# A change to a kernel

A Trainium2 kernel in raw Bass. Each change is traced through the code before it is run; then its result is given, and at the end why.

## The inputs

From the reference program:

~~~python
D_MODEL = 1024
BATCH = 1
SEQ = 512
DEPTH = 1
GRID_W = 64
CTX_LEN = 256
D_MIX = D_MODEL
RET_DIM = 64
RET_WIDTH = D_MIX // 2
RET_HEADS = RET_WIDTH // RET_DIM
RWKV_DIM = 64
RWKV_WIDTH = D_MIX - RET_WIDTH
RWKV_HEADS = RWKV_WIDTH // RWKV_DIM
DECAY_LORA = 64
ICLR_LORA = 64
GATE_LORA = 128
CHUNK = 128
CONV_W = 3
N_EXPERTS = 16
EC_CAPACITY = 2
D_EXPERT = D_MODEL
ROPE_BASE = 10000.0
NORM_EPS = 1e-6
RWKV_GN_EPS = 64e-5
RET_COLS = 5 * RET_WIDTH
RWKV_SPLITS = (RWKV_WIDTH, RWKV_WIDTH, RWKV_WIDTH, DECAY_LORA, DECAY_LORA, ICLR_LORA, GATE_LORA, GATE_LORA)
RWKV_COLS = sum(RWKV_SPLITS)
D_IN = RET_COLS + RWKV_COLS
DEPTH_2 = 2
N_MIXERS = 3
HEAD_DIM = 64
EPS = 1e-6
NEG_INF = -1e30
A_HEADS = D_MODEL // HEAD_DIM
A_WINDOWS = (128, 512, 2048)
A_DILATIONS = (1, 4, 16)
A_GROUPS = len(A_WINDOWS)
ROPE_THETA = 500000.0
ROPE_DIMS = HEAD_DIM // 4
B_CONV_WIDTH = 3
C_Q_HEADS = D_MODEL // HEAD_DIM
C_KV_HEADS = 4
C_THETA = 10000.0
Q_BLOCK = 128
D_FF = 4 * D_MODEL
def setup_inputs(seed=0):
    out = dict(first_inputs(seed))
    for name, value in second_inputs(seed + 1).items():
        if name != "x":
            out[name + "_2"] = value
    return out
def setup_inputs(seed=0):
    import zlib
    import numpy as np
    out = dict(_drawn_inputs(seed))
    spreads = {}
    factors = {'rwkv_lnx_b': 8.0,
     'norm1_2': 2.787,
     'a_q_gain_2': 8.0,
     'a_k_gain_2': 8.0,
     'norm2_2': 3.792}
    for name, (base, spread) in spreads.items():
        noise = np.random.default_rng([zlib.crc32(name.encode()), seed]).standard_normal(out[name].shape)
        drawn = base * np.exp(spread * noise) if base else spread * noise
        out[name] = __import__('jax').numpy.asarray(drawn.astype(out[name].dtype))
    for name, factor in factors.items():
        out[name] = (out[name] * factor).astype(out[name].dtype)
    return out
~~~

## The kernel

This version passes the check below. Parts that the changes do not touch are left out, as marked.

~~~python
from contextlib import ExitStack
import numpy as np
import concourse.bass as bass
from concourse import mybir
F32 = mybir.dt.float32
F32R = mybir.dt.float32r
U32 = mybir.dt.uint32
ALU = mybir.AluOpType
ACT = mybir.ActivationFunctionType
AX = mybir.AxisListType.X
P = 128
D = 1024
# ... lines 13 to 16 left out
NT = T // P
NTC = TC // P
HD = 64
CH = 64
# ... lines 21 to 43 left out
        self.sem, self.n = sem, 0
    def link(self, eng, ins):
        self.n += 1
        ins.then_inc(self.sem, 1)
        eng.wait_ge(self.sem, self.n)
    def mark(self, ins):
        self.n += 1
        ins.then_inc(self.sem, 1)
    def settle(self, eng):
        eng.wait_ge(self.sem, self.n)
# ... lines 54 to 58 left out
        self.slot, self.before = [], []
# ... lines 60 to 88 left out
    def add_matrix(self, w, rows, c0, c1, split=True, n_slot=SLOTS):
# ... lines 90 to 181 left out
    heads = np.arange(RET_H)
# ... lines 183 to 214 left out
    rows = [[("c", 8, a["c"]), ("c_ctx", 8, a["c_ctx"]), ("b_mod", 48, a["b_mod"]), ("gains", 32, a["norm_gains"])],
            [], []]
# ... lines 217 to 236 left out
    sem, st = g.sem, g.stream
# ... lines 238 to 250 left out
    rooted = sem("pre_mix_root_ready")
# ... lines 252 to 257 left out
    step = Tally(sem("front_steps"))
    rows = param_rows(a)
    g.col = {}
    for n, group in enumerate(rows):
        at = 0
        for name, k, _ in group:
# ... lines 264 to 275 left out
        ms, rt, rs = (sb("pre_mix_" + n, [P, n_tile]) for n in ("ms", "rt", "rs"))
        params = tmp.enter_context(nc.psum_tensor("param_cols", [P, 3, P], F32))
        part = [tmp.enter_context(nc.psum_tensor(f"mod_part{i}", [66, P], F32)) for i in range(2)]
        mod_acc = [tmp.enter_context(nc.psum_tensor(f"mod_acc{i}", [P, n_panel, 2], F32)) for i in range(2)]
        acc = [tmp.enter_context(nc.psum_tensor(f"pre_mix_t{i}", [P, T], F32)) for i in range(3)]
# ... lines 281 to 373 left out
            def keep(n):
                dve.wait_ge(st.used, p0 + n + 1)
                for h in halves:
                    last = V.tensor_copy(mod_rows[h, n, :], part[n % 2][h, :])
                last.then_inc(kept, 1)
# ... lines 379 to 411 left out
class TokenNorm:
    def __init__(self, nc, g, tmp, name, x, banks, gain, permuted, out=None, shift=None, hi=None, lo=None, xn=None, junk=None):
        sb = lambda n, s: tmp.enter_context(nc.sbuf_tensor(name + n, s, F32))
        self.nc, self.g, self.x, self.banks, self.gain, self.shift = nc, g, x, banks, gain, shift
# ... lines 416 to 420 left out
        self.rooted = g.sem(name + "_root_ready")
# ... lines 422 to 425 left out
        self.step = Tally(g.sem(name + "_steps"))
        self.junk = sb("_sq", [P, 2, D]) if junk is None else junk
        self.xn = sb("_xn", [P, NT, 2, D // 2]) if xn is None else xn
        self.ms, self.rt, self.rs = (sb(n, [P, NT]) for n in ("_ms", "_rt", "_rs"))
# ... lines 430 to 441 left out
    def scale(self, dve, j):
        c = self.rs[:, j:j + 1]
        dve.wait_ge(self.rooted, j + 1)
        self.step.link(dve, self.nc.vector.reciprocal(c, self.rt[:, j:j + 1]))
        halves = self.x[:, j].rearrange("p (c t) -> p c t", c=2)
        self.nc.vector.tensor_scalar(self.xn[:, j], halves, c, None, ALU.mult).then_inc(self.scaled, 1)
# ... lines 448 to 464 left out
    def lower(self, dve, k):
# ... lines 466 to 469 left out
        else:
            dve.wait_ge(self.rounded, k + 1)
            ins = self.nc.vector.scalar_tensor_tensor(self.lo[:, k], src, self.gain(k), self.hi[:, k].bitcast(F32), ALU.mult, ALU.subtract)
        ins.then_inc(self.written, 1)
class PostNorm:
    def __init__(self, nc, g, tmp, name, col, y, row, banks):
        sb = lambda n, s: tmp.enter_context(nc.sbuf_tensor(name + n, s, F32))
# ... lines 477 to 483 left out
        self.rooted = g.sem(name + "_root_ready")
        self.step = Tally(g.sem(name + "_steps"))
        self.diag = sb("_diag", [P, KD, P])
        self.junk = sb("_sq", [P, 2, 512])
        self.ms = sb("_ms", [P, NT, 2])
        self.rt, self.rs = (sb(n, [P, NT]) for n in ("_rt", "_rs"))
# ... lines 490 to 532 left out
    sem, st = g.sem, g.stream
# ... lines 534 to 536 left out
    emptied = sem("ret_banks_emptied")
    gated = sem("ret_gates_emptied")
    tables_loaded = sem("ret_tables_loaded")
    step = Tally(sem("ret_rope_steps"))
    with ExitStack() as tmp, nc.Block() as block:
        acc = [tmp.enter_context(nc.psum_tensor(f"ret_in{i}", [P, 512], F32)) for i in range(8)]
        prod = [tmp.enter_context(nc.sbuf_tensor(f"ret_rope{i}", [P, NT, RET_H, 32], F32)) for i in range(2)]
# ... lines 544 to 573 left out
        def rotate(dve, x):
            v = x[:, :, :].rearrange("p t (h d) -> p t h d", d=HD)
            x1, x2 = v[:, :, :, 0:32], v[:, :, :, 32:64]
            cos, sin = (rope[:, i].unsqueeze(2).to_broadcast([P, NT, RET_H, 32]) for i in range(2))
            step.mark(nc.vector.tensor_tensor(prod[0][:], x1, sin, ALU.mult))
            step.mark(nc.vector.tensor_tensor(prod[1][:], x2, sin, ALU.mult))
            step.settle(dve)
            step.mark(nc.vector.tensor_tensor(x1, x1, cos, ALU.mult))
            step.mark(nc.vector.tensor_tensor(x2, x2, cos, ALU.mult))
            step.settle(dve)
            step.mark(nc.vector.tensor_tensor(x1, x1, prod[1][:], ALU.subtract))
            step.mark(nc.vector.tensor_tensor(x2, x2, prod[0][:], ALU.add))
            step.settle(dve)
# ... lines 587 to 612 left out
def retention_states(nc, g, q_tok, k_tok, v_tok, qT, kT, S, fade, hop):
    sem = g.sem
# ... lines 615 to 618 left out
    step = Tally(sem("ret_state_steps"))
    n_chunk = NTC + NT
    jobs = [(x, hp) for hp in range(4) for x in "qk"]
    with ExitStack() as tmp, nc.Block() as block:
        vd = [tmp.enter_context(nc.sbuf_tensor(f"ret_vd{i}", [P, RET_H, 2, HD], F32)) for i in range(3)]
        acc = [tmp.enter_context(nc.psum_tensor(f"ret_t{i}", [P, 4, P], F32)) for i in range(2)]
# ... lines 625 to 657 left out
        def _(dve):
            V = nc.vector
            far = hop[:].unsqueeze(2).to_broadcast([P, 4, HD])
            def scale(c):
                if c >= 3:
                    dve.wait_ge(summed, c - 2)
                src = v_tok[:, c, :].rearrange("p (h v) -> p h v", v=HD)
                for d in range(2):
                    last = V.tensor_tensor(vd[c % 3][:, :, d], src, fade[:, d].unsqueeze(2).to_broadcast([P, RET_H, HD]), ALU.mult)
                last.then_inc(scaled, 1)
# ... lines 668 to 685 left out
def retention(nc, g, qT, kT, v_tok, gates, S, near, reach, latT):
    sem = g.sem
# ... lines 688 to 695 left out
    rooted = sem("ret_root_ready")
    normed = sem("ret_normed")
    step = Tally(sem("ret_norm_steps"))
    head = lambda e: slice(HD * e, HD * (e + 1))
    tile = lambda t: slice(P * t, P * (t + 1))
    with ExitStack() as tmp, nc.Block() as block:
        dec = [tmp.enter_context(nc.sbuf_tensor(f"ret_dec{e}", [P, NT, 2, P], F32)) for e in range(2)]
        qd = tmp.enter_context(nc.sbuf_tensor("ret_qd", [P, 2, T], F32))
        sq = tmp.enter_context(nc.sbuf_tensor("ret_sq", [P, 2, T], F32))
        rt = tmp.enter_context(nc.sbuf_tensor("ret_rt", [P, 2, T], F32))
        sc = [tmp.enter_context(nc.psum_tensor(f"ret_s{e}", [P, NT, P], F32)) for e in range(2)]
        y = [tmp.enter_context(nc.psum_tensor(f"ret_y{i}", [P, 2, 2, 2, P], F32)) for i in range(2)]
        ms = tmp.enter_context(nc.psum_tensor("ret_ms", [P, 2, T], F32))
# ... lines 709 to 770 left out
        def _(dve):
# ... lines 772 to 784 left out
            def mean(hp):
# ... lines 786 to 789 left out
            def norm(hp):
                dve.wait_ge(rooted, hp + 1)
                both = [gates[:, 4 * d + hp, :] for d in range(2)]
                scale = rt[:].rearrange("p b (i d t) -> p b i d t", i=2, d=2)
# ... lines 794 to 815 left out
def conv(nc, dve, step, g, idx, out, parts, n=P):
# ... lines 817 to 828 left out
def rwkv_project(nc, g, hT, low, rkv, loads, prep_of):
    sem, st = g.sem, g.stream
    p0 = st.taken
    lat, ctx = slice(TC, TA), slice(0, TC)
    step = Tally(sem("rw_conv_steps"))
# ... lines 834 to 839 left out
    with ExitStack() as tmp, nc.Block() as block:
        acc = [tmp.enter_context(nc.psum_tensor(f"rw_in{i}", [P, T], F32)) for i in range(6)]
        prep_banks = [tmp.enter_context(nc.psum_tensor(f"rw0_p{i}", [P, T], F32)) for i in range(2)]
# ... lines 843 to 945 left out
class RwkvPrep:
    def __init__(self, nc, g, hp, f, low, par, restart, temps, banks):
        nm = f"rw{hp}_"
        self.nc, self.g, self.hp, self.f, self.low, self.par, self.restart = nc, g, hp, f, low, par, restart
# ... lines 950 to 964 left out
        self.step = Tally(g.sem(nm + "prep_steps"))
# ... lines 966 to 969 left out
        self.sq = temp(6)
# ... lines 971 to 1011 left out
        self.nc.scalar.activation(self.sq, self.sq, ACT.Exp, scale=-0.5).then_inc(self.root_done, 1)
# ... lines 1013 to 1023 left out
        self.nc.scalar.activation(e1, e0, ACT.Exp, scale=DECAY).then_inc(self.exps_out, 1)
        self.nc.scalar.activation(e2, e2, ACT.Exp, scale=-DECAY).then_inc(self.exps_out, 1)
        act.wait_ge(self.exps_out, 4 * d + 2)
        self.nc.scalar.activation(e0, e0, ACT.Exp, scale=-DECAY).then_inc(self.exps_out, 1)
# ... lines 1028 to 1036 left out
        V = self.nc.vector
# ... lines 1038 to 1040 left out
        V = self.nc.vector
# ... lines 1042 to 1046 left out
        V, sg, (e0, e1, e2) = self.nc.vector, self.sg[d], self.ex[d]
# ... lines 1048 to 1058 left out
        V, f = self.nc.vector, self.f
# ... lines 1060 to 1064 left out
        V = self.nc.vector
# ... lines 1066 to 1073 left out
        V, f, (e0, e1, e2) = self.nc.vector, self.f, self.ex[d]
# ... lines 1075 to 1079 left out
    def carries(self, dve, d):
        V, f = self.nc.vector, self.f
        NB = TA // CH
        dve.wait_ge(self.exps_out, 4 * d + 1)
        self.step.link(dve, V.tensor_tensor(f.pe[:, d], f.pc[:, d], f.pn[:, d], ALU.mult))
        for s0, s1, n0 in ((0, NB - 1, 1),) if d == 0 else ((1, NBC, 0), (NBC + 1, NB, NBC), (0, 1, NB - 1)):
# ... lines 1086 to 1088 left out
class RwkvOut:
    def __init__(self, nc, g, hp, f, low, par, latT, banks):
        nm = f"rwo{hp}_"
        self.nc, self.g, self.hp, self.f, self.low, self.par, self.latT, self.banks = nc, g, hp, f, low, par, latT, banks
# ... lines 1093 to 1100 left out
        self.rooted = g.sem(nm + "rooted")
        self.gated = g.sem(nm + "gates")
        self.step = Tally(g.sem(nm + "steps"))
        self.y, self.sq = f.Y, f.R
# ... lines 1105 to 1136 left out
    def variance(self, dve):
        for d in range(2):
            dve.wait_ge(self.square_summed, d + 1)
            self.nc.vector.tensor_scalar(self.sq[:, d], self.banks[1][d][:], 1.0 / HD, GN_EPS, ALU.mult, ALU.add).then_inc(self.vared, 1)
    def finish(self, dve):
        V, y, step = self.nc.vector, self.y, self.step
        for d in range(2):
            dve.wait_ge(self.rooted, d + 1)
# ... lines 1145 to 1151 left out
class ModPanels:
    def __init__(self, nc, g, hp, rows, banks):
        nm = f"rwm{hp}_"
        self.nc, self.g, self.hp, self.rows = nc, g, hp, rows
# ... lines 1156 to 1159 left out
        self.step = Tally(g.sem(nm + "steps"))
        self.halves = (slice(0, 2), slice(64, 66))
        self.part = banks[0][0:66].rearrange("r (n c) -> r n c", n=self.n_panel)
# ... lines 1163 to 1172 left out
    def keep(self, act):
        act.wait_ge(self.g.stream.used, self.p0 + self.n_panel)
        for h in self.halves:
            last = self.nc.scalar.copy(self.rows[h], self.part[h])
        last.then_inc(self.kept, 1)
# ... lines 1178 to 1183 left out
    def add(self, dve):
        V, g, hp, step = self.nc.vector, self.g, self.hp, self.step
# ... lines 1186 to 1190 left out
        gains = lambda i: g.cols[:, g.col["gains"] + i * KD:g.col["gains"] + (i + 1) * KD]
# ... lines 1192 to 1194 left out
        elif hp in (0, 3):
            step.mark(V.tensor_tensor(g.post[:, hp // 3], g.mod[:, c0:c0 + KD, 0], gains(1 + 2 * (hp // 3)), ALU.mult))
def rwkv_scan(nc, g, hp, f, tri, prep_of, out_of):
    sem = g.sem
    nm = f"rws{hp}_"
    NB, NL = TA // CH, T // CH
    LV = 5
    pe_done = [sem(nm + f"pe_jobs{d}") for d in range(2)]
    dve_done = [sem(nm + f"dve_jobs{d}") for d in range(2)]
    act_done = [sem(nm + f"act_jobs{d}") for d in range(2)]
# ... lines 1205 to 1210 stand in the diff
    pe_jobs = ["SB", "SK", "SR", "KT", "M0", "BT", "AKV", "T1", "M1", "N1", "T2", "M2", "N2", "T3", "M3", "N3", "T4", "AT", "N4",
               "XA", "XV", "ZA", "ZV", "YA", "YV", "G", "H", "RP"] + states + ["Y"]
    dve_jobs = ["SB", "SK", "SR", "MT", "M1", "N1", "M2", "N2", "M3", "N3", "N4", "YA", "YV", "G", "H", "RP"] + ["S0"] + states
# ... lines 1214 to 1220 stand in the diff
        at = 0
        def carve(slots):
            nonlocal at
# ... lines 1224 to 1236 stand in the diff
        prep = prep_of([prep_banks] * 4) if prep_of else None
        out = out_of([prep_banks] * 3) if out_of else None
        mods = ModPanels(nc, g, hp, f.Y[0:66, 1].rearrange("r (n c) -> r n c", c=P), prep_banks)
        st, p0 = g.stream, g.stream.taken
        n_unit = KD * mods.n_panel
        turns = [("SB", 0), ("SK", 0), ("SB", 1), ("SK", 1), ("SR", 0), ("KT", 0), ("SR", 1), ("KT", 1), ("V", 0)]
        turns += [(job, d) for job in pe_jobs[4:] for d in range(2)]
        region = {turn: i % 3 for i, turn in enumerate(turns)}
        head = lambda h: slice(HD * h, HD * (h + 1))
        chunk = lambda s: slice(CH * s, CH * (s + 1))
        part = lambda d, name, b, n=NB // 2: bank[region[name, d]][b][:, 0:n * CH].rearrange("p (s t) -> p s t", t=CH)
# ... lines 1248 to 1259 left out
        def _(pe):
            mm = nc.tensor.matmul
            dve = lambda d, job: pe.wait_ge(dve_done[d], dve_jobs.index(job) + 1)
            act = lambda d, job: pe.wait_ge(act_done[d], act_jobs.index(job) + 1)
# ... lines 1264 to 1282 left out
            def run(name, d):
# ... lines 1284 to 1361 left out
                elif name == "H":
                    dve(d, "YV")
                    for h, s in both_heads(NB // 2):
                        dst = cell(d, name, h, s, NB // 2)
                        mm(dst, Bt[d][head(h), s], XV[d][head(h), s], start=True, stop=False)
                        last = mm(dst, Kt[d][head(h), s], Vt[head(h), s], start=False, stop=True)
                elif name == "RP":
                    dve(d, "G")
                    for h, s in both_heads(NL // 2):
                        last = mm(cell(d, name, h, s, NL // 2), XA[d][head(h), NBC + s], RB[d][head(h), s], start=True, stop=True)
                elif name[0] == "S":
                    n = int(name[1:])
# ... lines 1374 to 1381 stand in the diff
                    for h, s in both_heads(NL // 2):
                        dst = cell(d, name, h, s, NL // 2)
                        mm(dst, XV[d][head(h), NBC + s], RB[d][head(h), s], start=True, stop=False)
                        mm(dst, Vt[head(h), NBC + s], RK[d][head(h), s], start=False, stop=False)
                        last = mm(dst, S[d][head(h), NBC + s], Rp[d][head(h), s], start=False, stop=True)
                last.then_inc(pe_done[d], 1)
# ... lines 1388 to 1436 left out
        def _(dve):
            V = nc.vector
            mask = lambda i, d, n: tri[:, i, d].unsqueeze(1).to_broadcast([P, n, CH])
            def run(name, d):
                own = lambda job: dve.wait_ge(dve_done[d], dve_jobs.index(job) + 1)
                if name == "MT":
                    own("SB")
                    step.link(dve, V.tensor_tensor(MT[d], AT[d][:], mask(2, d, NB), ALU.mult))
                    two = tri[:, 8, 0].unsqueeze(1).to_broadcast([P, NB, CH])
                    V.tensor_tensor(MT[d], MT[d], two, ALU.add).then_inc(dve_done[d], 1)
                    return
                if name == "S0":
                    own("H")
                    a, b = order[d][0], order[d][1]
                    V.tensor_copy(S[d][:, b], H[d][:, a]).then_inc(dve_done[d], 1)
                    return
                dve.wait_ge(pe_done[d], pe_jobs.index(name) + 1)
# ... lines 1454 to 1459 left out
                elif name[0] in "MN":
                    lv = int(name[1])
                    buf = M if name[0] == "M" else MT
                    own(f"{name[0]}{lv - 1}" if lv > 1 else "MT")
                    for b, c in enumerate(halves):
                        last = V.tensor_tensor(buf[d][:, c], buf[d][:, c], part(d, name, b), ALU.add)
                elif name in ("YA", "YV"):
                    buf = XA if name == "YA" else XV
                    for b, c in enumerate(halves):
                        last = V.tensor_tensor(buf[d][:, c], buf[d][:, c], part(d, name, b), ALU.add)
# ... lines 1470 to 1476 stand in the diff
                        last = V.tensor_tensor(H[d][:, c], part(d, name, b), carry, ALU.mult)
                elif name == "RP":
                    for b, c in enumerate(half_lat):
                        r = f.R[:, d, c.start * CH:c.stop * CH].rearrange("p (s t) -> p s t", t=CH)
                        last = V.tensor_tensor(Rp[d][:, c], part(d, name, b, NL // 2), r, ALU.add)
# ... lines 1482 to 1490 stand in the diff
                    run(job, d)
                if prep and job == "MT":
# ... lines 1493 to 1500 left out
                elif prep and job == "N2":
                    dve.wait_ge(pe_done[0], pe_jobs.index("BT") + 1)
# ... lines 1503 to 1506 left out
                elif prep and job == "N4":
                    dve.wait_ge(pe_done[1], pe_jobs.index("BT") + 1)
# ... lines 1509 to 1518 left out
        def _(act):
            def run(name, d):
                act.wait_ge(pe_done[d], pe_jobs.index(name) + 1)
# ... lines 1522 to 1539 left out
            for job in act_jobs[1:]:
# ... lines 1541 to 1548 left out
                elif prep and job == "T2":
                    prep.exps(act, 0)
                elif prep and job == "AT":
                    prep.exps(act, 1)
                if out and job == "XV":
# ... lines 1554 to 1561 stand in the diff
            for lv in range(1, LV + 1):
                for d in range(2):
                    if lv == 1:
                        pool.wait_ge(dve_done[d], dve_jobs.index("SB") + 1)
                    if lv >= 3:
                        pool.wait_ge(pe_done[d], pe_jobs.index(f"T{lv - 2}") + 1)
                    nc.gpsimd.tensor_tensor(E[lv % 2][d][:], AT[d][:], tri[:, 2 + lv, d].unsqueeze(1).to_broadcast([P, NB, CH]),
                                            ALU.mult).then_inc(pool_done[d], 1)
                if prep and lv == 4:
                    pool.wait_ge(pe_done[0], pe_jobs.index("KT") + 1)
                    prep.scale_keys(pool, 0)
            if prep:
                pool.wait_ge(pe_done[0], pe_jobs.index("AT") + 1)
                prep.scale_normed(pool, 0)
                pool.wait_ge(pe_done[1], pe_jobs.index("AT") + 1)
                prep.scale_keys(pool, 1)
                prep.scale_normed(pool, 1)
def rwkv_out(nc, g, hp, f, low, par, latT):
    st = g.stream
    with ExitStack() as tmp, nc.Block() as block:
        acc = [tmp.enter_context(nc.psum_tensor(f"rwo{hp}_p{i}", [P, T], F32)) for i in range(6)]
        out = RwkvOut(nc, g, hp, f, low, par, latT, [acc[2 * i:2 * i + 2] for i in range(3)])
# ... lines 1584 to 1605 left out
def project_rows(nc, g, name, part, x, norm_of, x_after=None, xn=None, junk=None, begun=None):
# ... lines 1607 to 1613 left out
        acc = list(begun or [])
        acc += [tmp.enter_context(nc.psum_tensor(f"{name}_o{i}", [P, WIDE], F32)) for i in range(len(acc), 2 * NT)]
        acc = [b if len(b.shape) == 2 else b[:].rearrange("p j t -> p (j t)") for b in acc]
# ... lines 1617 to 1679 left out
        acc = [tmp.enter_context(nc.psum_tensor(f"{name}_o{i}", [P, WIDE], F32)) for i in range(2 * NT)]
# ... lines 1681 to 1755 left out
def router(nc, g, h2T, w_r, pick, tokrow, tokcol, xsT, selT, h2, sel):
    sem = g.sem
# ... lines 1758 to 1773 left out
    step = Tally(sem("router_steps"))
    rounds = CAP // 8
    with ExitStack() as tmp, nc.Block() as block:
        sb = lambda n, s, dt=F32: tmp.enter_context(nc.sbuf_tensor("router_" + n, s, dt))
# ... lines 1778 to 1780 left out
        rows = sb("logit_rows", [E_N, T])
# ... lines 1782 to 1785 left out
        bank = [tmp.enter_context(nc.psum_tensor(f"router_b{i}", [P, 512], F32)) for i in range(8)]
        logit, turn, both = bank[0], bank[1], bank[2:4]
# ... lines 1788 to 1908 left out
    at = expert_order().index
# ... lines 1910 to 1917 left out
def experts(nc, g, xsT, ye, selT, h2, sel):
    sem, st = g.sem, g.stream
# ... lines 1920 to 1932 left out
    with ExitStack() as tmp, nc.Block() as block:
# ... lines 1934 to 1936 left out
        acc = [[tmp.enter_context(nc.psum_tensor(f"moe_gu{i}{h}", [P, 512], F32)) for h in range(2)] for i in range(2)]
        turn = [tmp.enter_context(nc.psum_tensor(f"moe_t{i}", [P, 4, P], F32)) for i in range(2)]
# ... lines 1939 to 1950 left out
        def _(pe):
            last_turned = -1
            def early(t, i):
# ... lines 1954 to 1961 left out
                bank = turn[n % 2][:].rearrange("p k t -> p (k t)")
# ... lines 1963 to 2041 left out
        def _(dve):
# ... lines 2043 to 2049 left out
            def keep(t):
                for i, (first, n) in enumerate(steps[t]):
                    u = int(counts[t]) + i
                    bank = turn[n % 2][:].rearrange("p k t -> p (k t)")
                    dve.wait_ge(stepped, u + 1)
                    if first is None:
                        nc.vector.tensor_copy(xsT[:, n, 512:1024], bank).then_inc(step_kept, 1)
                        continue
                    part = xsT[:, n, 0:512]
                    if first == 0:
                        dve.wait_ge(st.used, gate_up_done(E_N // 2 - 1))
                        nc.vector.tensor_copy(part, bank).then_inc(step_kept, 1)
                    else:
                        dve.wait_ge(step_kept, u - 7)
                        nc.vector.tensor_tensor(part, part, bank, ALU.add).then_inc(step_kept, 1)
# ... lines 2065 to 2080 left out
        acc = [tmp.enter_context(nc.psum_tensor(f"moe_s{i}", [P, 512], F32)) for i in range(4)]
# ... lines 2082 to 2134 left out
GH = 8
HALF = GH * HD
N_GROUP = 6
PER_GROUP = 6 * NT
N_SLOT = N_GROUP * PER_GROUP
LAST_TURN = N_SLOT - 4
# ... lines 2141 to 2150 left out
def dilated(nc, g, f, groups, acc, spill, tables, restore, moves, num, md, o_tok, o_hi, o_lo):
    sem, st = g.sem, g.stream
    p0 = st.taken
    filled = sem("a_filled")
    emptied = sem("a_emptied")
    meaned = sem("a_mean_ready")
# ... lines 2157 to 2162 stand in the diff
    masked = sem("a_masked")
    maxed = sem("a_max_ready")
# ... lines 2165 to 2170 left out
    out_ready = sem("a_out_ready")
# ... lines 2172 to 2174 left out
    step = Tally(sem("a_steps"))
    spilled, restored, num_moved, md_moved = spill[1], restore[2], moves[0][2], moves[1][2]
    moved = 8 * len(moves)
# ... lines 2178 to 2180 left out
    flat = lambda x: x.rearrange("p j t -> p (j t)")
# ... lines 2182 to 2184 left out
        n, hp, i, s = units[u]
        return range(2 * i, 2 * i + 2) if is_near(n) else range(NT)
    with ExitStack() as tmp, nc.Block() as block:
# ... lines 2188 to 2198 left out
        def _(sp):
# ... lines 2200 to 2208 left out
            sp.wait_ge(out_ready, 1)
# ... lines 2210 to 2212 left out
            sp.wait_ge(q_turned, 4 * N_GROUP)
            sp.wait_ge(k_turned, 4 * N_GROUP)
# ... lines 2215 to 2217 left out
        def _(pe):
            w = None
            tp_free, pv_free = None, None
            def project(m):
# ... lines 2222 to 2226 left out
                if r == 0 and part:
                    pe.wait_ge(emptied, NT * (part - 1) + j + 1)
# ... lines 2229 to 2240 left out
            def turn_in(n, hp):
                nonlocal tp_free, pv_free
# ... lines 2243 to 2248 stand in the diff
                    last = nc.tensor.transpose(tp[:, j], f.q[:, j, c], g.ident[:])
                last.then_inc(q_turned, 1)
# ... lines 2251 to 2303 left out
            def turn_out(c):
                nonlocal tp_free
                if c == 0:
                    pe.wait_ge(out_ready, 1)
# ... lines 2308 to 2312 left out
            def turn_last(c):
                pe.wait_ge(out_ready, 2 + c)
# ... lines 2315 to 2345 left out
        def _(act):
            def empty(m):
# ... lines 2348 to 2357 left out
                        act.wait_ge(applied, 2 * (group_units[n - 2][-1] + 1))
                if j + 1 < NT:
# ... lines 2360 to 2365 stand in the diff
                nc.scalar.activation(f.rt[:, i % 2], f.ms[:, i % 2], ACT.Sqrt).then_inc(rooted, 1)
            def write_q(n, hp):
                act.wait_ge(q_turned, 4 * n + hp + 1)
                if is_near(n):
                    nc.scalar.copy(f.qT[:, hp, 0:HALO], flat(tp[:])[:, T - HALO:T])
                nc.scalar.copy(f.qT[:, hp, HALO:HALO + T], flat(tp[:])).then_inc(q_written, 1)
# ... lines 2372 to 2379 left out
            def copy(u, e):
                n = 2 * u + e
                act.wait_ge(turned, n + 1)
                if n >= 2:
                    act.wait_ge(applied, n - 1)
                nc.scalar.copy(f.pT[e][:], tp[:]).then_inc(copied, 1)
# ... lines 2386 to 2388 left out
            def round_out(half, c):
                act.wait_ge(o_turned, 4 * half + c + 1)
                nc.scalar.copy(o_hi[half][:, c], flat((sc[c % 2] if half else tp)[:])).then_inc(o_rounded, 1)
# ... lines 2392 to 2429 left out
        def _(dve):
            V = nc.vector
            def write_k(n, hp):
                dve.wait_ge(k_turned, 4 * n + hp + 1)
                V.tensor_copy(f.kT[:, hp, :], k_bank).then_inc(k_written, 1)
            def maxima(u, e):
# ... lines 2436 to 2443 left out
                m = groups[n].mask[:, js[0]:js[-1] + 1] if is_near(n) else groups[n].mask.unsqueeze(1).to_broadcast([P, NT, P])
                V.tensor_tensor(x, by_query(n, sc[e][:]), m, ALU.add).then_inc(masked, 1)
                dve.wait_ge(masked, k + 1)
                V.tensor_reduce(groups[n].md[:, js[0]:js[-1] + 1, 0, h], x, AX, ALU.max, negate=True).then_inc(maxed, 1)
            by_pair = lambda x: x.rearrange("p j e d -> p e j d")
# ... lines 2449 to 2490 stand in the diff
                dve.wait_ge(exped, 2 * (group_units[2][-1] + 1))
                step.link(dve, V.tensor_tensor(top[:], low[:, 0], low[:, 1], ALU.min))
# ... lines 2493 to 2504 left out
            def first_sum():
                step.link(dve, V.tensor_tensor(num[:, 0], num[:, 0], num[:, 1], ALU.add))
                V.tensor_tensor(o_tok.rearrange("p j (h d) -> p j h d", d=HD), num[:, 0], num[:, 2], ALU.add).then_inc(out_ready, 1)
                dve.wait_ge(out_ready, 1)
            def pair_shift():
                dve.wait_ge(num_moved, 2 * moved)
                dve.wait_ge(md_moved, 2 * moved)
# ... lines 2512 to 2542 left out
            def keep_last(hp):
# ... lines 2544 to 2549 left out
                V.tensor_tensor(out, num[:, 0, :, h], num[:, 2, :, h], ALU.add).then_inc(out_ready, 1)
            def reduce_out(half, c):
                dve.wait_ge(o_rounded, 4 * half + c + 1)
# ... lines 2553 to 2562 stand in the diff
                            keep(n, hp)
                        else:
                            keep_last(hp)
# ... lines 2566 to 2575 stand in the diff
                    first_weights()
                for i in range(3):
# ... lines 2578 to 2601 left out
def norm_slots(i):
    first = PER_GROUP * (i // 2) + 8 * (i % 2 + 1)
    return (first, first + 1, first + 2) if i == 2 * N_GROUP - 1 else (first, first + 2, first + 4)
# ... lines 2605 to 2614 left out
def mlp(nc, g, nm, yT, x, norm_of=None, store=None):
    sem, st = g.sem, g.stream
# ... lines 2617 to 2624 left out
    emptied = sem(nm + "_emptied")
# ... lines 2626 to 2631 left out
        acc = [tmp.enter_context(nc.psum_tensor(f"{nm}_o{i}", [P, WIDE], F32)) for i in range(NT)]
# ... lines 2633 to 2732 left out
def gated_conv(nc, g, yT, z_hi, z_lo):
    sem, st = g.sem, g.stream
    p0 = st.taken
    emptied = sem("gc_emptied")
    copied = sem("gc_b_c_copied")
    rounded = sem("gc_rounded")
    step = Tally(sem("gc_steps"))
# ... lines 2740 to 2745 left out
        acc = [[tmp.enter_context(nc.psum_tensor(f"gc_o{s}{i}", [P, T], F32)) for i in range(2)] for s in range(3)]
# ... lines 2747 to 2815 left out
def program(nc, a, out):
    with ExitStack() as ctx:
        g = Buffers()
        g.sb = lambda n, s, dt=F32: ctx.enter_context(nc.sbuf_tensor(n, s, dt))
        g.sb_in = lambda stack, n, s, dt=F32: stack.enter_context(nc.sbuf_tensor(n, s, dt))
        g.passing = []
        def sem(name):
            g.passing.append(nc.alloc_semaphore(name=name))
            return g.passing[-1]
# ... lines 2825 to 2832 left out
        g.sem = sem
        lasting = lambda n: ctx.enter_context(nc.semaphore(n))
        g.ident = g.sb("ident", [P, P])
# ... lines 2836 to 2844 left out
        num_moved, md_moved = lasting("near_sums_moved"), lasting("near_max_den_moved")
# ... lines 2846 to 2860 left out
        for hp in range(4):
# ... lines 2862 to 2899 left out
        with ExitStack() as first:
            latT = g.sb_in(first, "latT", [P, KD, T])
            lat_lo = g.twin("latT_lo", [P, KD, T], F32R)
            with ExitStack() as mix:
# ... lines 2904 to 2908 left out
                with ExitStack() as ret:
# ... lines 2910 to 2918 left out
                    with ExitStack() as tmp:
                        q_tok = g.sb_in(tmp, "ret_q", [P, NT, RET_W])
                        k_tok = g.sb_in(tmp, "ret_k", [P, NTC + NT, RET_W])
                        with ExitStack() as turns:
                            rope = g.sb_in(turns, "ret_rope_tab", [P, 2, NT, 32])
# ... lines 2924 to 2981 left out
            with ExitStack() as moe:
# ... lines 2983 to 3008 left out
                def normed(name, gain, layer, permuted):
# ... lines 3010 to 3019 left out
            with ExitStack() as att:
# ... lines 3021 to 3040 left out
                rope = g.sb_in(att, "a_rope", [P, 2, 2, NT, 8])
# ... lines 3042 to 3048 left out
                for j, lo, hi, first in ((0, 0, HALO, T - HALO), (0, HALO, P, 0), (1, 0, P, HALO), (2, 0, P, HALO + P), (3, 0, P, HALO + 2 * P)):
                    rows = slice(first // NT, (first + hi - lo) // NT)
                    moves += [(num[rows, 0].rearrange("p j h d -> p j (h d)"), near_num[lo:hi, j].rearrange("p h d -> p (h d)"), num_moved),
                              (md[rows, 0].rearrange("p j w h -> p j (w h)"), near_md[lo:hi, j].rearrange("p w h -> p (w h)"), md_moved)]
                groups = [Buffers() for _ in range(6)]
# ... lines 3054 to 3062 left out
                flat = num[:].rearrange("p g j h d -> p (g j h d)")
# ... lines 3064 to 3103 left out
~~~

## The check

Each version is built for the chip and then run in the instruction-level simulator with its race detector on. The run must end, and the outputs must be finite and agree with the reference within bounds. A version can fail by a data race, a semaphore race, a deadlock, NaN or inf, wrong values, a read of memory that it has not written, or a refusal by the build. The simulator fills memory that was never written with NaN and refuses most reads of bytes that still belong to an earlier tile.

## Change 1, to the kernel above

~~~diff
--- before.py
+++ after.py
@@ -1205,6 +1205,7 @@
     pool_done = [sem(nm + f"masks{d}") for d in range(2)]
     v_placed = sem(nm + "v_placed")
     v_turned = sem(nm + "v_turned")
+    zeroed = sem(nm + "other_heads_zeroed")
     step = Tally(sem(nm + "steps"))
     order = [list(range(NB)), list(range(NBC - 1, -1, -1)) + list(range(NB - 1, NBC - 1, -1))]
     states = [f"S{n}" for n in range(1, NB - 1)]
@@ -1214,7 +1215,7 @@
     act_jobs = ["KT", "M0", "BT", "AKV", "T1", "T2", "T3", "T4", "AT", "XA", "XV", "ZA", "ZV", "Y"]
     with ExitStack() as tmp, nc.Block() as block:
         b_ = lambda n, s=NB: [tmp.enter_context(nc.sbuf_tensor(f"{nm}{n}{d}", [P, s, CH], F32)) for d in range(2)]
-        AT, AK, M, E0, WV, Kt = (b_(n) for n in ("AT", "AK", "M", "E0", "WV", "Kt"))
+        AT, AK, E1, E0, WV, Kt = (b_(n) for n in ("AT", "AK", "E1", "E0", "WV", "Kt"))
         RB = b_("RB", NL)
         Vt = tmp.enter_context(nc.sbuf_tensor(nm + "Vt", [P, NB, CH], F32))
         spare = g.weight_spare[:]
@@ -1224,13 +1225,13 @@
             x = spare[:, at:at + slots * CH].rearrange("p (s t) -> p s t", t=CH)
             at += slots * CH
             return x
-        MT = [carve(NB) for _ in range(2)]
-        E1 = [carve(NB) for _ in range(2)]
+        both = [carve(2 * NB).rearrange("p (s h) t -> p s h t", h=2) for _ in range(2)]
+        M, MT = ([both[d][:, :, i] for d in range(2)] for i in range(2))
         RK = [carve(NL) for _ in range(2)]
         Bt = b_("Bt")
         T1, ZV = AK, WV
         XA, XV = AT, E0
-        At, GT, H, Rp, S = M, M, AK, WV, E1
+        At, GT, H, Rp, S = M, both, AK, WV, E1
         E = [E0, E1]
         bank = [[tmp.enter_context(nc.psum_tensor(f"{nm}q{r}{b}", [P, T], F32)) for b in range(2)] for r in range(3)]
         prep_banks = [tmp.enter_context(nc.psum_tensor(f"{nm}p{b}", [P, T], F32)) for b in range(2)]
@@ -1374,8 +1375,9 @@
                     dve(d, "H")
                     dve(d, f"S{n - 1}")
                     s = order[d][n]
-                    for h in range(2):
-                        last = mm(bank[region[name, d]][h][head(h), 0:HD], GT[d][head(h), s], S[d][head(h), s], start=True, stop=True)
+                    if n == 1:
+                        pe.wait_ge(zeroed, 2 + 2 * d)
+                    last = mm(bank[region[name, d]][0][:, 0:HD], GT[d][:, s].rearrange("p h t -> p (h t)"), S[d][:, s], start=True, stop=True)
                 elif name == "Y":
                     dve(d, "RP")
                     dve(d, states[-1])
@@ -1470,7 +1472,8 @@
                 elif name == "G":
                     two = tri[:, 8, 0].unsqueeze(1).to_broadcast([P, NB // 2, CH])
                     for b, c in enumerate(halves):
-                        last = V.tensor_tensor(GT[d][:, c], part(d, name, b), two, ALU.add)
+                        for h in range(2):
+                            last = V.tensor_tensor(GT[d][head(h), c, h], part(d, name, b)[head(h)], two[head(h)], ALU.add)
                 elif name == "H":
                     for b, c in enumerate(halves):
                         carry = f.carry[:, d, c].unsqueeze(2).to_broadcast([P, NB // 2, CH])
@@ -1482,9 +1485,8 @@
                 elif name[0] == "S":
                     n = int(name[1:])
                     s, s1 = order[d][n], order[d][n + 1]
-                    for h in range(2):
-                        last = V.scalar_tensor_tensor(S[d][head(h), s1], bank[region[name, d]][h][head(h), 0:HD], f.carry[head(h), d, s:s + 1],
-                                                      H[d][head(h), s], ALU.mult, ALU.add)
+                    last = V.scalar_tensor_tensor(S[d][:, s1], bank[region[name, d]][0][:, 0:HD], f.carry[:, d, s:s + 1], H[d][:, s],
+                                                  ALU.mult, ALU.add)
                 last.then_inc(dve_done[d], 1)
             for job in dve_jobs:
                 for d in range(2):
@@ -1554,8 +1556,12 @@
                     out.squares(act)
                 elif out and job == "ZV":
                     out.root(act)
-                    mods.keep(act)
-                elif job == "ZV":
+                if job == "ZV":
+                    for d in range(2):
+                        for h, after in ((0, "XA"), (1, "YV")):
+                            act.wait_ge(pe_done[d], pe_jobs.index(after) + 1)
+                            zero = g.ident[head(1 - h), chunk(h)].unsqueeze(1).to_broadcast([HD, NB, CH])
+                            nc.scalar.copy(GT[d][head(1 - h), :, h], zero).then_inc(zeroed, 1)
                     mods.keep(act)
         @block.gpsimd
         def _(pool):
@@ -2157,6 +2163,7 @@
     rooted = sem("a_root_ready")
     normed = sem("a_normed")
     tables_loaded = sem("a_tables_loaded")
+    sq_written = sem("a_squares_written")
     q_turned, k_turned = sem("a_q_turned"), sem("a_k_turned")
     q_written, k_written = sem("a_q_written"), sem("a_k_written")
     scored = sem("a_scored")
@@ -2243,6 +2250,8 @@
                 c = slice(hp * P, (hp + 1) * P)
                 if hp == 0:
                     pe.wait_ge(normed, 4 * (n + 1))
+                elif hp == 2 and n + 1 == N_GROUP:
+                    pe.wait_ge(normed, 4 * (n + 1) + 2)
                 if tp_free:
                     pe.wait_ge(*tp_free)
                 for j in range(NT):
@@ -2360,6 +2369,14 @@
                     act.wait_ge(filled, (NT - 1) * part + j + 1)
                 else:
                     act.wait_ge(st.used, p0 + m // NT + 1)
+                if part % 3 < 2:
+                    if j == 0 and part % 3:
+                        act.wait_ge(normed, 4 * n + 2)
+                    elif j == 0 and n == 3:
+                        act.wait_ge(num_moved, moved)
+                    elif j == 0 and n > 3:
+                        act.wait_ge(out_ready, 1)
+                    nc.scalar.activation(groups[n].sq[:, j], flat(acc[j][:]), ACT.Square).then_inc(sq_written, 1)
                 nc.scalar.copy((f.q, f.k, groups[n].v)[part % 3][:, j, :], flat(acc[j][:])).then_inc(emptied, 1)
             def root(i):
                 act.wait_ge(meaned, i + 1)
@@ -2449,42 +2466,50 @@
             def keep(n, hp):
                 dve.wait_ge(applied, 2 * (group_units[n][(hp + 1) * len(group_units[n]) // 4 - 1] + 1))
                 V.tensor_copy(by_pair(groups[n].num[:, :, 2 * hp:2 * hp + 2, :]), pv[:]).then_inc(kept, 1)
+            def sum_squares(i, j0, j1):
+                if i == 6 and j0 == 0:
+                    dve.wait_ge(md_moved, moved)
+                dve.wait_ge(sq_written, NT * i + j1)
+                sq = groups[i // 2].sq[:, j0:j1].rearrange("p j (h d) -> p j h d", d=HD)
+                step.mark(V.tensor_reduce(f.ms[:, i % 2, j0:j1], sq, AX, ALU.add))
             def mean(i):
-                n = i // 2
-                x = (f.q, f.k)[i % 2]
-                sq = groups[n].sq
-                if i == 6:
-                    dve.wait_ge(num_moved, moved)
-                    dve.wait_ge(md_moved, moved)
-                dve.wait_ge(emptied, NT * (3 * n + i % 2 + 1))
-                step.link(dve, V.tensor_tensor(sq, x, x, ALU.mult))
-                step.link(dve, V.tensor_reduce(f.ms[:, i % 2], sq.rearrange("p j (h d) -> p j h d", d=HD), AX, ALU.add))
+                sum_squares(i, NT - 1, NT)
+                step.settle(dve)
+                dve.wait_ge(emptied, NT * (3 * (i // 2) + i % 2 + 1))
                 V.tensor_scalar(f.ms[:, i % 2], f.ms[:, i % 2], 1.0 / HD, EPS, ALU.mult, ALU.add).then_inc(meaned, 1)
-            def scale(i):
+            def scale(i, h=slice(0, GH)):
                 x = (f.q, f.k)[i % 2]
                 if i == 0:
                     dve.wait_ge(tables_loaded, 16 * len(tables))
                     step.link(dve, V.tensor_scalar(f.gains[:, 0:3], f.gains[:, 0:3], HD ** -0.5, None, ALU.mult))
-                dve.wait_ge(rooted, i + 1)
-                step.link(dve, V.reciprocal(f.rt[:, i % 2], f.rt[:, i % 2]))
-                heads = x.rearrange("p j (h d) -> p j h d", d=HD)
-                step.link(dve, V.tensor_tensor(heads, heads, f.rt[:, i % 2].unsqueeze(3).to_broadcast([P, NT, GH, HD]), ALU.mult))
-                gain = f.gains[:, 3 * (i % 2) + i // 2 % 3].unsqueeze(1).to_broadcast([P, NT * GH, HD])
-                rows = x.rearrange("p j (h d) -> p (j h) d", d=HD)
-                step.link(dve, V.tensor_tensor(rows, rows, gain, ALU.mult))
-            def rotate(i):
+                if h.start == 0:
+                    dve.wait_ge(rooted, i + 1)
+                    step.link(dve, V.reciprocal(f.rt[:, i % 2], f.rt[:, i % 2]))
+                n_head = h.stop - h.start
+                heads = x.rearrange("p j (h d) -> p j h d", d=HD)[:, :, h]
+                step.link(dve, V.tensor_tensor(heads, heads, f.rt[:, i % 2, :, h].unsqueeze(3).to_broadcast([P, NT, n_head, HD]), ALU.mult))
+                gain = f.gains[:, 3 * (i % 2) + i // 2 % 3].unsqueeze(1)
+                if n_head == GH:
+                    rows = x.rearrange("p j (h d) -> p (j h) d", d=HD)
+                    step.link(dve, V.tensor_tensor(rows, rows, gain.to_broadcast([P, NT * GH, HD]), ALU.mult))
+                else:
+                    for j in range(NT):
+                        step.mark(V.tensor_tensor(heads[:, j], heads[:, j], gain.to_broadcast([P, n_head, HD]), ALU.mult))
+                    step.settle(dve)
+            def rotate(i, h=slice(0, GH)):
                 n = i // 2
                 sq = groups[n].sq
-                heads = (f.q, f.k)[i % 2].rearrange("p j (h d) -> p j h d", d=HD)
-                prod = [sq[:, c, 0:GH * NT * 8].rearrange("p (j h d) -> p j h d", j=NT, h=GH) for c in range(4)]
+                n_head = h.stop - h.start
+                heads = (f.q, f.k)[i % 2].rearrange("p j (h d) -> p j h d", d=HD)[:, :, h]
+                prod = [sq[:, c, 0:n_head * NT * 8].rearrange("p (j h d) -> p j h d", j=NT, h=n_head) for c in range(4)]
                 x1, x2 = heads[:, :, :, 0:8], heads[:, :, :, 8:16]
-                cos, sin = (groups[n].rope[:, c].unsqueeze(2).to_broadcast([P, NT, GH, 8]) for c in range(2))
+                cos, sin = (groups[n].rope[:, c].unsqueeze(2).to_broadcast([P, NT, n_head, 8]) for c in range(2))
                 for dst, part, tab in ((prod[0], x1, cos), (prod[1], x2, sin), (prod[2], x2, cos), (prod[3], x1, sin)):
                     step.mark(V.tensor_tensor(dst, part, tab, ALU.mult))
                 step.settle(dve)
                 V.tensor_tensor(x1, prod[0], prod[1], ALU.subtract).then_inc(normed, 1)
                 V.tensor_tensor(x2, prod[2], prod[3], ALU.add).then_inc(normed, 1)
-                dve.wait_ge(normed, 2 * (i + 1))
+                dve.wait_ge(normed, 2 * (i + 1) + (2 if h.start else 0))
             def first_shift():
                 dve.wait_ge(num_moved, moved)
                 dve.wait_ge(md_moved, moved)
@@ -2553,10 +2578,6 @@
                 V.tensor_tensor(o_lo[half][:, c], flat((sc[c % 2] if half else tp)[:]), o_hi[half][:, c].bitcast(F32),
                                 ALU.subtract).then_inc(o_lowered, 1)
             for m in range(N_TIME):
-                for n in range(N_GROUP):
-                    t = m - (PER_GROUP * (n + 1) if n + 1 < N_GROUP else LAST_TURN)
-                    if 0 <= t < 4:
-                        write_k(n, t)
                 for u, (n, hp, i, s) in enumerate(units):
                     if m == s + 6 and (u + 1 == len(units) or units[u + 1][0:2] != (n, hp)):
                         if n + 1 < N_GROUP:
@@ -2566,10 +2587,24 @@
                     if m == s + 1:
                         maxima(u, 0)
                         maxima(u, 1)
+                for n in range(N_GROUP):
+                    t = m - (PER_GROUP * (n + 1) if n + 1 < N_GROUP else LAST_TURN)
+                    if 0 <= t < 4:
+                        write_k(n, t)
                 for i in range(2 * N_GROUP):
+                    if m == norm_slots(i)[0] - 1:
+                        sum_squares(i, 0, NT - 1)
                     for slot, do in zip(norm_slots(i), (mean, scale, rotate)):
-                        if m == slot:
+                        if m != slot:
+                            continue
+                        if i + 1 < 2 * N_GROUP or do is mean:
                             do(i)
+                        elif do is scale:
+                            scale(i, slice(0, GH // 2))
+                            rotate(i, slice(0, GH // 2))
+                        else:
+                            scale(i, slice(GH // 2, GH))
+                            rotate(i, slice(GH // 2, GH))
                 if m == FIRST_WEIGHTS:
                     first_shift()
                 if m == FIRST_WEIGHTS + 1:
~~~

### Trace

1. Hunks in order.
- Scan: a new semaphore `zeroed`.
- `E1` moves from the spare buffer to its own SBUF tensor. `M` moves into the spare, interleaved with `MT` in `both[d]` of shape [P, NB, 2, CH]; `GT` becomes `both`.
- PE state step: one 128-row matmul into bank half 0 replaces two 64-row ones, with a `zeroed` wait at n == 1.
- DVE `G`: four writes, each to one head's partitions and slot h. DVE state step: one instruction over 128 partitions.
- ACT at `ZV`: four copies of zeros into the other heads' blocks, then `mods.keep`.
- Attention: a new semaphore `sq_written`; PE waits for `normed` + 2 at hp == 2 of the last group; ACT writes squares from PSUM into `groups[n].sq`.
- DVE: `sum_squares` takes over the reduction in `mean`, whose multiply goes; `scale` and `rotate` take a head range; `write_k` moves after `keep` and `maxima`; the last k normalisation is split in two.

2. Space and carving. TA = 768 and CH = 64, so NB = 12, NL = 8, NBC = 4. The spare took 12+12+12+12+8+8 = 64 slots; it now takes 24+24+8+8 = 64. The `b_` tensors swap `M` for `E1`, of equal size. No growth.

3. Are the views still legal? `M[d]` is `both[d][:, :, 0]`, so `M[d][head(h), s]` is still 64 contiguous columns. DVE uses `buf[d][:, c]` against the 3-D `part`, and a stepped slot is fine there. `E1` is now a handle; the pool writes it as `E[lv % 2][d][:]` and the states index it as `S[d][:, s1]`, both of which a handle takes. `E0`, in the same list, is a handle too.

4. Is the block matmul the same sum? The stationary operand `GT[d][:, s].rearrange("p h t -> p (h t)")` is 128 adjacent columns. `G` fills rows head(0) of slot 0 and rows head(1) of slot 1. The zero copies fill `GT[d][head(1 - h), :, h]`: rows 64–127 of slot 0 and rows 0–63 of slot 1. The source `g.ident[head(1 - h), chunk(h)]` is an off-diagonal block of the identity, hence zero, on the output's own partitions. Output row 64h + t is then the sum over head h alone. The right side `S[d][:, s]` has all 128 partitions written, by `S0` or by the previous state step. The output is 128 × 64 fp32, 256 bytes in one bank. Equal.

5. Can the zeros hit live data? Slot 0 is `M`/`At`, slot 1 is `MT`. ACT reaches the copies after its `ZV` jobs, so PE has finished through `ZV`. The slot 1 copy waits for `pe_done` at `YV`, the correction product. `G`, `H`, `RP` and the states come after that; the printed ones among `H`, `RP` and `Y` read `Bt`, `XV`, `Kt`, `Vt`, `XA`, `RB`, `RK`, `S`, `Rp`, none of them `M` or `MT`. The operands of `XA` to `G` are left out. DVE's `G` writes are disjoint from the zeros, and DVE waits for PE's `G`, which follows `YV` in order.

6. Counts on `zeroed`: ACT emits d0h0, d0h1, d1h0, d1h1. The PE waits are 2 for d = 0 and 4 for d = 1. One in-order engine increments, so 2 means both copies of d = 0. The wait at n == 1 covers later n.

7. Does that wait close a cycle? ACT waits for PE's `YV`, which needs `ZV` copies ACT has already issued. PE waits for `zeroed` only at `S1`, after `YV`. `mods.keep` now follows the `YV` waits; a cycle would need PE to wait for `kept` before `YV`. Those PE lines are left out, so this stays a small open risk.

8. DVE operands. `G` reads PSUM and `tri`, both from head(h); the state step has one PSUM input, a per-partition scalar and `H`. The Trainium skill's PSUM page allows one PSUM tensor input for VectorE, and that holds. The SBUF inputs start in one quadrant.

9. Squares, group n. With m = 8·part + 4r + j, q is emptied at m = 24n+4..7 and k at 24n+12..15. `sum_squares(i, 0, 3)` runs at 24n+7 or 24n+15 and waits for 4i+3; `mean` waits for 4i+4. ACT emits four per q or k part, so for i = 0, 5 and 11 the totals are 4, 24 and 48. They match. The square and the copy read the same bank on one engine, and `emptied` rides on the later copy. The three-tile and one-tile reductions are both marked before `step.settle(dve)`, so the in-place scaling reads finished sums.

10. Can ACT overwrite `sq` while `rotate` still uses it? For k, ACT waits for `normed` ≥ 4n+2, the total after q's rotation. For q of n = 1 and 2 no wait is added. However `write_q(n-1, hp)` waits for `q_turned`, and PE raised that after `normed` ≥ 4n, both rotations of the previous group. Those writes belong to m = 24n+hp, before 24n+4; ACT's loop itself is left out. That closes it subject to the loop order.

11. Groups 3 to 5. The DVE wait on `num_moved` disappears; ACT waits for it before its first square of n = 3, and DVE's use of `sq` follows through `sq_written`. `first_shift` still waits for `num_moved` on DVE ahead of `first_sum`. For n > 3 ACT waits for `out_ready` ≥ 1 from `first_sum`, which in program order had sheltered the old DVE writes. Could ACT at m = 100 stall on something `first_sum` needs from ACT later? `first_sum` needs the `keep` of group 2, at s+6, and the weights after `FIRST_WEIGHTS`. Those slots are left out, so the timing is not provable.

12. For k, ACT at 24n+12 waits for DVE's rotation at slot 24n+12. That needs `rooted`, for which `scale` sits at 24n+10, so its root must be issued before then. No cycle appears in the printed slots.

13. The split last k: slots 136, 137, 138. q brings `normed` to 22, the first half to 24, the second to 26; `rotate` waits for 24 and 26. PE waits for 24 at hp 0 and 26 at hp 2. Heads 0–3 are columns 0–255, that is hp 0 and 1, so PE's early columns are disjoint from those DVE still scales. The reciprocal runs only where `h.start == 0`, once. The gain shape [P, 4, 64] fits `heads[:, j]`. `prod` needs 4·4·8 = 128 of 512 columns.

14. `write_k` after `keep` and `maxima`: `maxima` at m uses units with s = m-1, whose keys were written in an earlier trip. `keep` uses s = m-6. A cycle would arise if PE placed a score that awaits this trip's key write before the awaited apply. PE's loop is left out; the distance of six slots speaks against it.

15. Weighing. Every printed count, shape and block agrees. The riskiest new access is the zero copy over `MT`, closed by the `YV` wait and PE's `zeroed` wait at `S1`. What remains is a possible deadlock in the hidden slot order, from `out_ready` on ACT, `mods.keep`, or the moved `write_k`. The forecast is a pass.

Verdict before the run: it passes the check (chance of passing: 73 in 100).

### Result

The version passed the check. It also gave the right result on a Trainium2 chip.

## Why change 1 passed

A near version failed with a data race:

~~~text
RaceCondition: Serialization hazard (Pool instruction with Q7 core 4 writing SBUF partitions 64-79 then Pool instruction with Q7 core 0 writing SBUF partitions 64-79): the earlier instruction is Pool instruction #57 and engine Pool is only synchronized with Pool instructions through #51 when the current instruction issues; two Q7 cores both reading, or both writing, the same 16 SBUF partitions at the same time can corrupt data and hang the Pool engine (seen on trn2 hardware). Make the Pool engine wait for the earlier instruction's completion before it issues the current one.
Earlier instruction:
[cut]
~~~

From that version to this one (the hunks that bear on the fault; 7 others are left out):

~~~diff
--- before.py
+++ after.py
@@ -1557,6 +1557,10 @@
                 elif out and job == "ZV":
                     out.root(act)
-                    mods.keep(act)
-                elif job == "ZV":
+                if job == "ZV":
+                    for d in range(2):
+                        for h, after in ((0, "XA"), (1, "YV")):
+                            act.wait_ge(pe_done[d], pe_jobs.index(after) + 1)
+                            zero = g.ident[head(1 - h), chunk(h)].unsqueeze(1).to_broadcast([HD, NB, CH])
+                            nc.scalar.copy(GT[d][head(1 - h), :, h], zero).then_inc(zeroed, 1)
                     mods.keep(act)
         @block.gpsimd
@@ -1579,9 +1583,4 @@
                 prep.scale_keys(pool, 1)
                 prep.scale_normed(pool, 1)
-            for d in range(2):
-                pool.wait_ge(pe_done[d], pe_jobs.index("XA") + 1)
-                nc.gpsimd.memset(GT[d][head(1), :, 0], 0.0).then_inc(zeroed, 1)
-                pool.wait_ge(pe_done[d], pe_jobs.index("YV") + 1)
-                nc.gpsimd.memset(GT[d][head(0), :, 1], 0.0).then_inc(zeroed, 1)
 def rwkv_out(nc, g, hp, f, low, par, latT):
     st = g.stream
~~~

The easiest place to break was the clearing of the other heads' blocks, which overwrites `M` and `MT` storage while earlier products may still need it, and on which engine it runs.

The order is kept by `act.wait_ge(pe_done[d], pe_jobs.index(after) + 1)` with `(0, "XA"), (1, "YV")` before each copy, and by `pe.wait_ge(zeroed, 2 + 2 * d)` before the first 128-row state product. The zeros themselves come from an off-diagonal block of `g.ident`.

The near version had the same waits, but on Pool, followed by `nc.gpsimd.memset(GT[d][head(1), :, 0], 0.0)`. That operand starts at partition 64, so core 0 writes 64-79. The message's earlier write by core 4 fits a Pool operand that starts at partition 0. The pair is likely instruction #57, one of the `prep` operations just before (perhaps `prep.scale_normed(pool, 1)`, whose body is left out), and a `head(1)` memset. The PE waits did not cover #57: Pool was synchronised only through #51.

The deciding rule is the message's: two Q7 cores must not write the same 16 partitions without a wait between them. This version issues the zeroing as `nc.scalar.copy` on ACT, so no Pool instruction with a shifted start remains in the printed Pool block.

The trace in hindsight. The forecast was right. Steps 4 to 6 decided it: the zero block, the `XA` and `YV` waits before the copies, and the `zeroed` counts of 2 and 4 recount correctly. The trace did not remark that the choice of ACT rather than Pool matters, which is what the near version's run shows.

Steps 5, 7, 10, 11, 12 and 14 rested partly on left-out lines: operands from `XA` to `G`, where `kept` is awaited, ACT's loop order, the `FIRST_WEIGHTS` slots, the place of `root`, and PE's loop. The simulator pass settles the open deadlock doubts about `out_ready`, `mods.keep` and the moved `write_k` for the simulated program; the chip result is separately given as right.

To carry over. When a change clears half the partitions of a tile, check which engine does it: on Pool, an operand starting at partition 64 assigns the Q7 cores differently from one starting at 0, and needs a wait or an explicit drain that covers the earlier Pool instruction that wrote those partitions; a wait on PE that does not cover it is not enough.
